# A change to a kernel

A Trainium2 kernel in raw Bass. Each change is traced through the code before it is run; then its result is given, and at the end why.

## The inputs

From the reference program:

~~~python
D_MODEL = 1024
BATCH = 1
SEQ = 1024
DEPTH = 1
CHUNK = 64
D_MLSTM = D_MODEL // 2
D_POOL = D_MODEL - D_MLSTM
N_HEADS = 4
HEAD_DIM = D_MLSTM // N_HEADS
CONV_WIDTH = 4
POOL_WINDOWS = (2, 4, 8, 16)
N_POOL_GROUPS = len(POOL_WINDOWS)
POOL_GROUP_DIM = D_POOL // N_POOL_GROUPS
N_EXPERT_GROUPS = 4
EXPERTS_PER_GROUP = 8
N_EXPERTS = N_EXPERT_GROUPS * EXPERTS_PER_GROUP
TOP_K = 2
D_EXPERT = D_MODEL // 2
MOE_BLOCK = 128
EPS = 1e-6
COL_U = 0
COL_V = COL_U + D_MLSTM
COL_O = COL_V + D_MLSTM
COL_I = COL_O + D_MLSTM
COL_F = COL_I + N_HEADS
COL_P = COL_F + N_HEADS
IN_COLS = COL_P + D_POOL
N_MIXERS = 3
N_HEADS_2 = 16
HEAD_DIM_2 = D_MODEL // N_HEADS_2
Q_BLOCK = 128
SG_CHUNK = 128
SG_WIDTH = D_MODEL
SG_GROUPS = 8
SG_GROUP_DIM = SG_WIDTH // SG_GROUPS
CONV_WIDTH_2 = 31
D_FF = 4 * D_MODEL
N_A = (DEPTH + 2) // N_MIXERS
N_B = (DEPTH + 1) // N_MIXERS
N_C = DEPTH // N_MIXERS
_drawn_inputs = setup_inputs
def setup_inputs(seed=0):
    out = dict(first_inputs(seed))
    for name, value in second_inputs(seed + 1).items():
        if name != "x":
            out[name + "_2"] = value
    return out
def setup_inputs(seed=0):
    import zlib
    import numpy as np
    out = dict(_drawn_inputs(seed))
    spreads = {}
    factors = {'b_igate': 200.0,
     'mlstm_norm_g': 3.845,
     'b_pool': 3.77,
     'b_router_group': 4.393,
     'b_router_expert': 4.141,
     'final_g': 2.733,
     'norm_mix_2': 7.982,
     'fox_q_norm_2': 8.0,
     'fox_k_norm_2': 8.0,
     'norm_mlp_2': 8.0}
    for name, (base, spread) in spreads.items():
        noise = np.random.default_rng([zlib.crc32(name.encode()), seed]).standard_normal(out[name].shape)
        drawn = base * np.exp(spread * noise) if base else spread * noise
        out[name] = jnp.asarray(drawn.astype(out[name].dtype))
    for name, factor in factors.items():
        out[name] = (out[name] * factor).astype(out[name].dtype)
    return out
~~~

## The kernel

This version passes the check below. Parts that the changes do not touch are left out, as marked.

~~~python
from contextlib import ExitStack
import concourse.bass as bass
from concourse import mybir
F32 = mybir.dt.float32
F32R = mybir.dt.float32r
I32 = mybir.dt.int32
U32 = mybir.dt.uint32
BF16 = mybir.dt.bfloat16
ALU = mybir.AluOpType
ACT = mybir.ActivationFunctionType
X = mybir.AxisListType.X
P = 128
S = 1024
D = 1024
TT = S // P
KT = D // P
HALF = 512
EPS = 1e-6
SHIFT_A, SCALE_A, GATE_A, SHIFT_F, SCALE_F, GATE_F = range(6)
# ... lines 20 to 31 left out
MAXB = S * 2 // P + NE
HF = 16
# ... lines 34 to 38 left out
def build(nc, a, out):
    top = ExitStack()
    with top:
        def sbuf(ctx, name, shape, dt=F32):
            return ctx.enter_context(nc.sbuf_tensor(name, shape, dt))
        sems = []
        def phase(f, *more, free=True):
            def sem(name):
                sems.append(nc.alloc_semaphore(name))
                return sems[-1]
            f(nc, a, sbuf, sem, psum, bank, ident, ones, mhalf, mods, *more)
            if free:
                nc.clear_and_free_semaphores(sems)
                nc.all_engine_barrier()
                sems.clear()
        psum = top.enter_context(nc.psum_tensor("psum", [P, 8, HALF], F32))
        bank = [psum[:, i, :] for i in range(8)]
        ident = sbuf(top, "ident", [P, P])
        ones = sbuf(top, "ones", [P, P])
        mhalf = sbuf(top, "minus_half", [P, 1])
        mods = nc.dram_tensor("modulation_rows", [12, D], F32, kind="Internal").ap()
        normed_dram = nc.dram_tensor("normed_rows", [S, D], F32, kind="Internal").ap()
        moe_dram = nc.dram_tensor("expert_rows", [MAXB * P, D], F32, kind="Internal").ap()
        f_dram = nc.dram_tensor("log_forget_sums", [HF, S], F32, kind="Internal").ap()
        heads_dram = nc.dram_tensor("heads_outputs", [D, S], F32, kind="Internal").ap()
        rows_dram = (nc.dram_tensor("decay_rows", [TT, HM * P], F32, kind="Internal").ap(),
                     nc.dram_tensor("inter_rows", [TT, HM * P], F32, kind="Internal").ap(),
                     nc.dram_tensor("state_decays", [1, TT * HM], F32, kind="Internal").ap())
        x1_dram = nc.dram_tensor("first_residual", [S, D], F32, kind="Internal").ap()
        x2_dram = nc.dram_tensor("second_residual", [S, D], F32, kind="Internal").ap()
        x3_dram = nc.dram_tensor("third_residual", [S, D], F32, kind="Internal").ap()
        parts = nc.dram_tensor("hidden_parts", [7, FF // (4 * P), P, 2, HALF], F32, kind="Internal").ap()
        stored = nc.alloc_semaphore("heads_stored")
        gated = nc.alloc_semaphore("w_out_gated")
        arena = (nc.sbuf_base + 31) // 32 * 32
        def place(name, kb, shape, dt=F32):
            return nc.alloc_sbuf_tensor_at(name, shape, dt, offset=arena + kb * 1024)
        grow = place("fox_gate_row", 34, [P, D])
        o_ahead = [place(f"fox_out_o_{k}", kb, [P, D]) for k, kb in enumerate((70, 78, 38, 46, 54, 62, 86))]
        w_ahead = [place(f"fox_w_out_{k}", kb, [P, D]) for k, kb in enumerate((74, 82, 42, 50, 58, 66))]
        with ExitStack() as xs:
# ... lines 80 to 93 stand in the diff
    w_in_pk = w_in.rearrange("(p k) n -> p k n", k=KT)
    DM = HM * P
    decay_dram, inter_dram, aprev_dram = rows_dram
    gl8, gm8, em8, oh, mem, io = chosen
    with ExitStack() as ctx:
# ... lines 99 to 138 left out
        xr = sgo
# ... lines 140 to 151 left out
        s_ma, s_ms, s_me, s_mw = [sem("m_" + n) for n in ("acc", "sums", "row", "stored")]
        s_x = [sem(f"y_x{n}") for n in range(4)]
        s_sq, s_e, s_rs, s_sc, s_h, s_tr, s_hh, s_hl = [sem("y_" + n) for n in
            ("square", "eps", "rstd", "scaled", "h", "turned", "h_high", "h_low")]
        idm = sem("y_ident")
        wq, wk = xr[:, 0, 0:DM].rearrange("p (h e) -> p h e", e=P), xr[:, 0, DM:2 * DM].rearrange("p (h e) -> p h e", e=P)
        wqT, wkT = xr[:, 1, 0:DM].rearrange("p (h e) -> p h e", e=P), xr[:, 1, DM:2 * DM].rearrange("p (h e) -> p h e", e=P)
# ... lines 159 to 161 left out
        r_z, r_abs, r_ln, r_ch, r_exp, r_st, r_tr, r_pk = [sem("g_" + n) for n in
            ("mask", "abs", "log", "chain", "exp", "stored", "turned", "columns")]
# ... lines 164 to 175 left out
        grow = wb[:, 1].rearrange("p k t -> p (k t)")
# ... lines 177 to 185 left out
        d_x, d_x1, d_xn = [[sem(f"d_{n}{u}") for u in range(2)] for n in ("x", "x1", "normed")]
# ... lines 187 to 207 left out
        def turned(t):
# ... lines 209 to 215 left out
        with nc.Block() as block:
            @block.sync
            def _(sp):
# ... lines 219 to 222 left out
                def x_tile(t):
# ... lines 224 to 226 left out
                    sp.dma_start(xr[:, t % 4, :], a["x"][0, t * P:(t + 1) * P, :]).then_inc(s_x[t % 4], 16)
# ... lines 228 to 259 left out
                sp.dma_start(spare[:, 3, :], a["norm1_g"].to_broadcast([P, D])).then_inc(s_gr, 16)
# ... lines 261 to 288 left out
                def rows(c):
                    if c >= 1:
                        sp.wait_ge(c_dl, 2 * c - 1)
                    sp.dma_start(negm, decay_dram[c:c + 1, :].to_broadcast([P, DM])).then_inc(d_neg, 16)
                    if c >= 1:
                        if c >= 2:
                            sp.wait_ge(c_qs, c - 1)
                        sp.dma_start(inter, inter_dram[c:c + 1, :].to_broadcast([P, DM])).then_inc(d_int, 16)
# ... lines 297 to 304 left out
                sp.dma_start(aprb[:], aprev_dram.to_broadcast([P, TT * HM])).then_inc(d_apr, 16)
                sp.wait_ge(s_lo, NT - 1)
                sp.dma_start(grow, mods[GATE_A:GATE_A + 1, :].to_broadcast([P, D])).then_inc(d_gate, 16)
# ... lines 308 to 312 left out
                sp.dma_start(shift2, mods[SHIFT_F:SHIFT_F + 1, :].to_broadcast([P, D])).then_inc(d_rows, 16)
# ... lines 314 to 320 left out
                sp.dma_start(scale2, mods[SCALE_F:SCALE_F + 1, :].to_broadcast([P, D])).then_inc(d_rows, 16)
                sp.wait_ge(o_wg, 8)
                sp.dma_start(gain2, a["norm2_g"].to_broadcast([P, D])).then_inc(d_rows, 16)
                sp.wait_ge(o_wl, 8)
                x_again(0)
                for i in range(1, TT + 2):
                    if i >= 2:
                        sp.wait_ge(n_x1, i - 1)
                        sp.dma_start(x1_dram[(i - 2) * P:(i - 1) * P, :], xt[:, i % 2, :]).then_inc(d_x1[i % 2], 16)
                    if 1 <= i < TT - 1:
                        rows(i + 1)
                    if i >= 2:
                        sp.wait_ge(n_xn, i - 1)
                        sp.dma_start(normed_dram[(i - 2) * P:(i - 1) * P, :], xn[:, i % 2, :]).then_inc(d_xn[i % 2], 16)
# ... lines 335 to 341 left out
            def _(pool):
                pool.memset(bt[:], 0.0).then_inc(z, 1)
                pool.memset(zrow[:], 0.0).then_inc(z, 1)
                pool.memset(ones[:], 1.0).then_inc(idm, 1)
                pool.memset(ident[:], 0.0).then_inc(idm, 1)
                pool.memset(mhalf[:], -0.5).then_inc(idm, 1)
# ... lines 348 to 354 left out
                for t in range(TT):
# ... lines 356 to 358 left out
                    pool.tensor_tensor(stat[:, t, 1:2], stat[:, t, 0:1], mhalf[:], ALU.pow).then_inc(s_rs, 1)
# ... lines 360 to 387 left out
                def decay_log(c):
# ... lines 389 to 392 left out
                    pool.tensor_tensor(d, by_head(negm), pk[:, c, 0, :].unsqueeze(2).to_broadcast([P, HM, P]), ALU.add).then_inc(c_dl, 1)
# ... lines 394 to 396 left out
                def skips(c):
# ... lines 398 to 400 left out
                    pool.tensor_tensor(b, u, pcol[:, 24:28].unsqueeze(2).to_broadcast([P, HM, P]), ALU.mult).then_inc(c_bp, 1)
# ... lines 402 to 404 left out
                    pool.tensor_tensor(o, o, pcol[:, 20:24].unsqueeze(2).to_broadcast([P, HM, P]), ALU.mult).then_inc(c_bp, 1)
                def gated_weights(n):
                    pool.wait_ge(d_wo[n], 16)
                    pool.tensor_tensor(wo_raw[n], wo_raw[n], grow, ALU.mult).then_inc(o_wg, 1)
# ... lines 409 to 441 left out
            def _(act):
# ... lines 443 to 456 left out
                def high(n):
# ... lines 458 to 625 left out
            def _(dve):
# ... lines 627 to 649 left out
                def low(n):
# ... lines 651 to 745 left out
                picks = [0]
# ... lines 747 to 770 left out
                for i in range(TT + 3):
                    y, n, lg = i - 1, i - 2, i - 3
                    b = n % 2
                    if 0 <= n < TT:
                        dve.wait_ge(o_mm, n + 1)
                        dve.wait_ge(d_x[b], 16 * (n // 2 + 1))
                        dve.tensor_tensor(xt[:, b, :], xt[:, b, :], psum[:, 5:7, :].rearrange("p b n -> p (b n)"), ALU.add).then_inc(n_x1, 1)
# ... lines 778 to 833 left out
                    if i < TT:
# ... lines 835 to 861 left out
                        dve.tensor_tensor(hn.rearrange("p (b h e) -> p b h e", b=2, h=2), num[:, :, :, 0:P],
                                          pairs(cst[:, 5, :]).unsqueeze(3).to_broadcast([P, 2, 2, P]), ALU.mult).then_inc(c_hn, 1)
# ... lines 864 to 866 left out
            def _(pe):
                def turn(t):
# ... lines 869 to 871 left out
                    if t >= 2:
                        pe.wait_ge(s_hl, t - 1)
                    for k in range(KT):
                        ins = pe.transpose(turned(t)[:, k, :], hrow[:, t % 2, k:D:KT], ident[:])
                    ins.then_inc(s_tr, 1)
# ... lines 877 to 924 left out
                pe.wait_ge(s_hl, 1)
# ... lines 926 to 931 left out
                pe.wait_ge(s_hl, 4)
# ... lines 933 to 940 left out
                pe.wait_ge(s_hl, TT)
# ... lines 942 to 995 left out
                for i in range(TT + 3):
# ... lines 997 to 1023 left out
                    if lg == TT - 1:
                        keep_busy(pe, bank[0], ident, 2)
                    if 0 <= lg < TT:
# ... lines 1027 to 1031 left out
                        pe.matmul(bank[7][:, 0:NG], ones[0:1, :], br[:], start=False, stop=True).then_inc(n_lg, 1)
                        if lg == TT - 1:
                            keep_busy(pe, bank[0], ident, 3)
# ... lines 1035 to 1056 left out
                    if n == 0:
                        keep_busy(pe, bank[7], ident, 2)
                    if n == TT - 1:
                        keep_busy(pe, bank[0], ident, 3)
# ... lines 1061 to 1073 left out
                    if i == 0:
                        pe.wait_ge(p_ev, 2 * HM)
                        keep_busy(pe, bank[7], ident, 6)
                    if i == 1:
                        keep_busy(pe, bank[7], ident, 3)
                    if i < TT:
                        pe.wait_ge(c_hn, i + 1)
# ... lines 1081 to 1087 stand in the diff
        bexp = sbuf(ctx, "block_expert", [1, MAXB], I32)
        npair = sbuf(ctx, "block_pairs", [1, 1], I32)
        WE = KT * DE
# ... lines 1091 to 1097 left out
        with ExitStack() as c2:
# ... lines 1099 to 1104 left out
            gg = sbuf(c2, "gated", [P, DE])
# ... lines 1106 to 1132 left out
            row = sbuf(c2, "slot_row_float", [P, 2, TT])
# ... lines 1134 to 1138 left out
            turned = psum[:, 0:2, :].rearrange("p b n -> p (b n)")
            s_ix, s_tr, s_hh, s_hl = [sem("b_" + n) for n in ("index", "turned", "h_high", "h_low")]
            s_wh, s_wl, s_us = [sem("b_" + n) for n in ("w_high", "w_low", "w_used")]
            s_sg, s_gg, s_gt, s_gh, s_gl, s_ob = [sem("b_" + n) for n in ("silu", "gated", "gatedT", "g_high", "g_low", "out_copied")]
            s_own, s_own2 = sem("b_carrier"), sem("b_carrier2")
            t_cz = sem("t_causal")
            t_gr, t_fg, t_wq = sem("t_row_vectors"), sem("t_row_gain"), sem("t_w_qkv")
            s_last = sem("b_last_stores")
            s_om = sem("b_out_scaled")
            grow = late[:, 0:D]
            w_pk = a["fox_w_in_2"][0].rearrange("(p k) n -> p k n", k=KT)
            s_x = [sem("b_gather0"), sem("b_gather1")]
            s_out = [sem("b_store0"), sem("b_store1")]
            t_c, t_cm, t_rk, t_ch, t_bt, t_be, t_np, t_row, t_oh, t_sl, t_st, t_go, t_ex, t_x1, t_tob = [sem("t_" + n) for n in
                ("consts", "before_mask", "ranks", "chain", "experts_turned", "block_experts", "pairs", "rows", "onehots", "slots", "slots_ready", "gate_in", "exps", "residual", "block_tokens")]
            HW_ = WE // 2
            def over(x, n):
                return x.unsqueeze(len(x.shape)).to_broadcast([*x.shape, n])
# ... lines 1157 to 1182 left out
            with nc.Block() as block:
                @block.sync
                def _(sp):
# ... lines 1186 to 1192 left out
                    sp.wait_ge(t_np, 1)
                    for s, kind in enumerate(("gate", "up")):
# ... lines 1195 to 1202 stand in the diff
                        with sp.If(e_now != e_before):
                            for kind in kinds:
# ... lines 1205 to 1223 left out
                    for g in range(3):
                        sp.dma_start(w_qkv[:, :, g * P:(g + 1) * P], w_pk[:, 0:4, g * D:g * D + P]).then_inc(t_wq, 16)
# ... lines 1226 to 1233 stand in the diff
                    pool.memset(before[:], 1.0).then_inc(t_cm, 1)
                    pool.wait_ge(t_cm, 2)
# ... lines 1236 to 1247 left out
                    for m in range(3):
                        if m == 2:
                            pool.wait_ge(t_np, 1)
                            pool.wait_ge(s_tr, 1)
                        pool.tensor_copy(idx[:, m % 2:m % 2 + 1], slots[:, m:m + 1]).then_inc(s_ix, 1)
                        pool.wait_ge(s_ix, m + 1)
                        pool.indirect_dma_start(xg[:, m % 2, :], None, normed_dram,
                                                bass.IndirectOffsetOnAxis(ap=idx[:, m % 2:m % 2 + 1], axis=0)).then_inc(s_x[m % 2], 16)
                    def gather(n, u, left):
                        if left >= 2:
                            v = 1 - u
                            pool.wait_ge(s_tr, n + 2)
# ... lines 1260 to 1262 left out
                            pool.indirect_dma_start(xg[:, v, :], None, normed_dram,
                                                    bass.IndirectOffsetOnAxis(ap=idx[:, v:v + 1], axis=0)).then_inc(s_x[v], 16)
                    def evacuate(n, u, left):
                        if left >= 1:
                            pool.wait_ge(s_ob, n + 2)
                            pool.tensor_tensor(ob[:, u, :], ob[:, u, :], grow, ALU.mult).then_inc(s_om, 1)
                        if left >= 2:
# ... lines 1270 to 1272 left out
                            pool.dma_start(moe_dram[bass.ds(n * P, P), :], ob[:, u, :]).then_inc(s_out[u], 16)
                    def step(n, u, left):
                        gather(n, u, left)
# ... lines 1276 to 1282 stand in the diff
                    pool.tensor_copy(idb[:], ident[:]).then_inc(t_cz, 1)
                    pool.wait_ge(t_cz, 2)
                    pool.affine_select(out=cf, in_=cf, compare_op=ALU.is_ge, fill=-NEG, base=0,
# ... lines 1286 to 1291 stand in the diff
                    for u in range(2):
                        pool.wait_ge(s_out[u], n_pairs * 16)
# ... lines 1294 to 1297 left out
                def _(pe):
                    pe.sem_inc(s_ob, 1)
                    def turn(u):
                        for k in range(KT):
                            ins = pe.transpose(bank[k // 4][:, (k % 4) * P:(k % 4 + 1) * P], xg[:, u, k:D:KT], ident[:])
                        ins.then_inc(s_tr, 1)
# ... lines 1304 to 1326 left out
                    keep_busy(pe, bank[7], ident, 5)
# ... lines 1328 to 1335 left out
                    keep_busy(pe, bank[7], ident, 5)
                    pe.wait_ge(s_x[0], 16)
                    turn(0)
                    keep_busy(pe, bank[7], ident, 2)
                    pe.wait_ge(s_hl, 1)
                    project(bank[2], 0, 0)
                    keep_busy(pe, bank[7], ident, 4)
# ... lines 1343 to 1348 left out
                    keep_busy(pe, bank[7], ident, 3)
                    def products(n, u, left):
                        if left >= 1:
                            pe.wait_ge(s_hl, n + 2)
# ... lines 1353 to 1358 left out
                        if left == 0:
                            keep_busy(pe, bank[7], ident, 2)
# ... lines 1361 to 1375 left out
                    keep_busy(pe, bank[7], ident, 5)
                @block.scalar
                def _(act):
                    def high_h(m):
                        act.wait_ge(s_tr, m + 1)
                        if not isinstance(m, int) or m >= 1:
                            act.wait_ge(s_hl, m)
                        act.activation(hTh[:].rearrange("p k t -> p (k t)"), turned, ACT.Copy).then_inc(s_hh, 1)
# ... lines 1384 to 1389 stand in the diff
                    act.wait_ge(s_us, 2)
                    act.activation(sg[:], bank[2], ACT.Silu).then_inc(s_sg, 1)
# ... lines 1392 to 1394 left out
                    def step(n, u, left):
# ... lines 1396 to 1416 left out
                        if left == 0:
                            act.wait_ge(s_om, n)
                            act.sem_inc(s_own2, 1)
                            act.dma_start(moe_dram[bass.ds(n * P - P, P), :], ob[:, 1 - u, :]).then_inc(s_last, 16)
                            act.wait_ge(s_ob, n + 2)
                            act.sem_inc(s_own2, 1)
                            act.dma_start(moe_dram[bass.ds(n * P, P), :], ob[:, u, :]).then_inc(s_last, 16)
# ... lines 1424 to 1426 left out
                def _(dve):
                    def low_h(m):
                        dve.wait_ge(s_hh, m + 1)
                        dve.tensor_tensor(hTl[:].rearrange("p k t -> p (k t)"), turned,
                                          hTh[:].rearrange("p k t -> p (k t)").bitcast(F32), ALU.subtract).then_inc(s_hl, 1)
                    def gated(m, s):
# ... lines 1433 to 1454 left out
                    link(dve.tensor_tensor(rank[:], bank[0][:, 0:TT * NE].rearrange("p (t e) -> p t e", e=NE), starts[:].unsqueeze(1).to_broadcast([P, TT, NE]), ALU.add))
                    dve.wait_ge(t_bt, 2)
                    dve.tensor_copy(bexp[:], bank[2][0:1, 0:MAXB]).then_inc(t_be, 1)
                    link(dve.tensor_tensor(t3[:], oh[:], rank[:].unsqueeze(1).to_broadcast([P, 2, TT, NE]), ALU.mult))
                    link(dve.tensor_reduce(row[:], t3[:], X, ALU.add))
                    link(dve.tensor_scalar(blk[:], row[:], 1.0 / P, 0.5 / P - 0.5, ALU.mult, ALU.add))
                    link(dve.tensor_scalar(blk[:], blk[:], WHOLE, None, ALU.add))
                    link(dve.tensor_scalar(blk[:], blk[:], WHOLE, float(P), ALU.subtract, ALU.mult))
                    dve.tensor_tensor(pos[:], row[:], blk[:], ALU.subtract).then_inc(t_row, 1)
                    dve.tensor_tensor(ohb[:], iblk[:].unsqueeze(1).unsqueeze(1).to_broadcast([P, 2, TT, MAXB]), over(blk[:], MAXB), ALU.is_equal).then_inc(t_oh, 1)
                    dve.wait_ge(t_row, 1)
                    for k in range(2):
                        dve.tensor_tensor(ohp[:, k], ipos[:].unsqueeze(1).to_broadcast([P, TT, P]), over(pos[:, k], P), ALU.is_equal).then_inc(t_oh, 1)
# ... lines 1468 to 1473 left out
                    dve.tensor_copy(rows_i[:], row[:]).then_inc(t_ch, 1)
# ... lines 1475 to 1481 left out
                    link(dve.reciprocal(gate2[:, :, 0], er[:]))
                    link(dve.tensor_tensor(gate2[:, :, 1], gate2[:, :, 0], ed[:], ALU.mult))
# ... lines 1484 to 1486 left out
                    gated(0, 1)
                    low_h(1)
                    split_low(dve, "gate", 2, 0)
                    def step(n, u, left):
# ... lines 1491 to 1498 left out
                        if left >= 1:
                            gated(n + 1, up_at(n + 1))
                        if left >= 2:
                            split_low(dve, "gate", gate_at(n + 2), 1 - u, (0,))
# ... lines 1503 to 1509 stand in the diff
                    over_blocks(dve, step)
def keep_busy(pe, out, ident, n):
    for _ in range(n):
        ins = pe.matmul(out.rearrange("p (j t) -> p j t", t=P), ident[:], ident[:].unsqueeze(1).to_broadcast([P, HALF // P, P]), start=True, stop=True)
    return ins
def split_mm(pe, out, stationary, moving, start, stop):
    (sh, sl), (mh, ml) = stationary, moving
# ... lines 1517 to 1523 stand in the diff
        hTh = sbuf(outer, "fox_hT_high", [P, KT, S], F32R)
        hTl = sbuf(outer, "fox_hT_low", [P, KT, S], F32R)
        with ExitStack() as c2:
# ... lines 1527 to 1546 left out
            F = late[:, 0:2 * S].rearrange("p (h s) -> p h s", h=2)
            pe_ = late[:, 2 * S:2 * S + 11 * P]
            po_ = late[:, 2 * S + 11 * P:2 * S + 26 * P]
            o = late[:, 2 * S + 26 * P:3 * S + 26 * P]
# ... lines 1551 to 1559 left out
            qs.append(sbuf(c2, "q_stacked_odd", [P, 2, S], F32R))
            kh.append(sbuf(c2, "k_high_twice_odd", [P, 2, S], F32R))
            kl.append(sbuf(c2, "k_low_odd", [P, 2, S], F32R))
# ... lines 1563 to 1573 stand in the diff
            s_wf, s_wfh, s_wfl, s_lz, s_ft, s_fx, s_fa, s_fe, s_fl, s_fm, s_fs, s_fst = [sem("v_" + n) for n in
                ("wforget", "high", "low", "logits", "turned", "rows", "abs", "exp", "ln", "log_forget", "sums", "stored")]
            s_la = sem("v_last")
            turned = [psum[:, b:b + 2, :].rearrange("p b (k t) -> p (b k) t", t=P) for b in (0, 2)]
# ... lines 1578 to 1612 left out
            with nc.Block() as block:
                @block.sync
                def _(sp):
# ... lines 1616 to 1621 left out
                    def forget(i, h):
                        if i >= 1:
                            sp.wait_ge(s_add, 16 * (i - 1) + 8 * h + 8)
                        sp.dma_start(F[:, h, :], f_dram[2 * i + h:2 * i + h + 1, :].to_broadcast([P, S])).then_inc(s_f[h], 16)
                    def residual(t):
                        if t >= 3:
                            sp.wait_ge(s_tr, t - 2)
                        sp.dma_start(xr[t % 3], x1_dram[t * P:(t + 1) * P, :]).then_inc(s_x1[t % 3], 16)
                    def forget_half(c):
                        at = slice(c * HALF, (c + 1) * HALF)
                        sp.wait_ge(s_fs, c + 1)
                        sp.dma_start(f_dram[:, at], fr[:, 1, :]).then_inc(s_fst, 16)
# ... lines 1634 to 1636 left out
                        for h in range(2):
                            sp.dma_start(F[:, h, at], f_dram[h:h + 1, at].to_broadcast([P, HALF])).then_inc(s_f[h], 16)
                    def store(t):
                        sp.wait_ge(s_xo, t + 1)
                        sp.dma_start(x2_dram[t * P:(t + 1) * P, :], zr[:, t % 2, :]).then_inc(s_xs[t % 2], 16)
# ... lines 1642 to 1668 left out
                    for i in range(PAIRS):
# ... lines 1670 to 1675 left out
                        if i == PAIRS - 1:
                            sp.wait_ge(s_pj, 2 * NT)
                            sp.dma_start(grow[:], mods[6 + GATE_A:7 + GATE_A, :].to_broadcast([P, D])).then_inc(s_wa, 16)
                            for k in range(6):
                                sp.dma_start(w_ahead[k][:], w_out[k * P:(k + 1) * P, :]).then_inc(s_wa, 16)
                            sp.wait_ge(s_st, 16 * (PAIRS - 1))
                            for k in range(7):
                                sp.dma_start(o_ahead[k][:], o_dram[k * P:(k + 1) * P, :]).then_inc(s_ah, 16)
                        sp.wait_ge(s_o, 8 * i + 8)
                        sp.dma_start(o_dram[i * P:(i + 1) * P, :], o[:]).then_inc(s_st, 16)
                    sp.wait_ge(s_ah, 112)
                @block.gpsimd
                def _(pool):
                    def gather(t):
                        if t >= 2:
                            pool.wait_ge(s_x2, t - 1)
                        for k, r in enumerate((r0, r1)):
                            pool.indirect_dma_start(r[:, t % 2, :], None, moe_dram,
                                                    bass.IndirectOffsetOnAxis(ap=rows_i[:, k, t:t + 1], axis=0)).then_inc(s_g[k][t % 2], 16)
                    def rstd(t):
# ... lines 1696 to 1701 left out
                        pool.tensor_tensor(stat[:, t, 2:4], stat[:, t, 0:2], mhalf[:].to_broadcast([P, 2]), ALU.pow).then_inc(s_rt, 1)
                    def root(m):
# ... lines 1704 to 1708 left out
                        pool.tensor_tensor(ss[:, m % 2, :], ss[:, m % 2, :], mhalf[:].to_broadcast([P, 8]), ALU.pow).then_inc(s_rq, 1)
                    def clear_even():
                        pool.memset(kl[0][:].bitcast(F32), 0.0).then_inc(s_c, 1)
                    def clear_odd():
                        for u in range(2):
                            pool.wait_ge(s_xs[u], 16 * (TT // 2))
                        pool.memset(kl[1][:].bitcast(F32), 0.0).then_inc(s_kz, 1)
# ... lines 1716 to 1743 left out
                        root(n // 2 + 3)
                        root(n // 2 + 4)
# ... lines 1746 to 1756 stand in the diff
                        if c >= 1:
                            pe.wait_ge(s_fx, c)
# ... lines 1759 to 1761 left out
                    def project(q, ks):
# ... lines 1763 to 1767 left out
                        if i == 0:
                            pe.wait_ge(s_hl, t + 1)
# ... lines 1770 to 1779 left out
                    def logits(n, u):
# ... lines 1781 to 1785 left out
                        if j == 0:
                            pe.wait_ge(s_hl, TT)
# ... lines 1788 to 1798 left out
                        pe.matmul(bank[b + c // HALF][:, m - P:m], idb[:], cm[:], start=False, stop=True).then_inc(s_lg, 1)
# ... lines 1800 to 1836 left out
                    def turn_batch(m):
# ... lines 1838 to 1843 left out
                        pe.wait_ge(s_qn, m + 1)
                        for x in range(2):
# ... lines 1846 to 1854 stand in the diff
                    turn_rows(2)
                    keep_busy(pe, bank[7], ident, 1)
                    project(1, range(0, 8))
                    turn_rows(3)
                    keep_busy(pe, bank[7], ident, 2)
# ... lines 1860 to 2014 left out
                def _(act):
# ... lines 2016 to 2040 left out
                    def copy_out(n):
# ... lines 2042 to 2045 left out
                        if g == 0 and h == 0 and i >= 1:
                            act.wait_ge(s_st, 16 * i)
# ... lines 2048 to 2083 left out
                    def out_rows(t):
                        act.wait_ge(s_rt, t + 1)
                        act.wait_ge(s_xn, t + 1)
                        act.activation(zr[:, t % 2, :], zr[:, t % 2, :], ACT.Copy, scale=stat[:, t, 2:3]).then_inc(s_xo, 1)
                    def high_rows(t):
                        act.wait_ge(s_tr, t + 1)
                        act.activation(hTh[:, :, t * P:(t + 1) * P], turned[t % 2], ACT.Copy).then_inc(s_hh, 1)
                    def square_joined(t):
# ... lines 2092 to 2094 left out
                        act.activation(junk[:], xr[t % 3], ACT.Square, scale=D ** -0.5, accum_out=stat[:, t, 0:1]).then_inc(s_sq1, 1)
# ... lines 2096 to 2105 left out
                    def high_forget():
                        act.wait_ge(s_wf, 32)
# ... lines 2108 to 2113 stand in the diff
                    square_joined(1)
                    square_final(1)
# ... lines 2116 to 2287 left out
                def _(dve):
# ... lines 2289 to 2292 left out
                    def forgotten(n, u):
# ... lines 2294 to 2306 left out
                        dve.tensor_tensor_reduce(probs(n, u), psum[:, b:b + 2, :].rearrange("p b n -> p (b n)")[:, 0:width], F[:, h, 0:width],
# ... lines 2308 to 2349 left out
                    def normed(m):
# ... lines 2351 to 2354 left out
                        dve.tensor_tensor(at, at, ss[:, m % 2, :].unsqueeze(2).to_broadcast([P, 8, DH]), ALU.mult).then_inc(s_qn, 1)
                    def low_batch(m):
# ... lines 2357 to 2365 left out
                        if m == 4:
                            dve.wait_ge(s_kz, 1)
# ... lines 2368 to 2373 left out
                    def first_result(t):
# ... lines 2375 to 2377 left out
                        dve.scalar_tensor_tensor(xr[t % 3], r0[:, t % 2, :], gate2[:, t, 0:1], xr[t % 3], ALU.mult, ALU.add).then_inc(s_mg, 1)
                    def second_result(t):
                        dve.wait_ge(s_g[1][t % 2], 16 * (t // 2) + 16)
                        dve.wait_ge(s_mg, t + 1)
                        dve.scalar_tensor_tensor(xr[t % 3], r1[:, t % 2, :], gate2[:, t, 1:2], xr[t % 3], ALU.mult, ALU.add).then_inc(s_x2, 1)
                    def final_scaled(t):
# ... lines 2384 to 2386 left out
                        dve.tensor_tensor(zr[:, t % 2, :], xr[t % 3], final, ALU.mult).then_inc(s_z, 1)
                    def low_rows(t):
                        dve.wait_ge(s_hh, t + 1)
                        dve.tensor_tensor(hTl[:, :, t * P:(t + 1) * P], turned[t % 2], hTh[:, :, t * P:(t + 1) * P].bitcast(F32), ALU.subtract).then_inc(s_hl, 1)
# ... lines 2391 to 2399 stand in the diff
                            dve.wait_ge(s_fst, 16 * c)
                        dve.tensor_scalar(fr[:, 0, :], bank[7][0:HF, :], fb[:], None, ALU.add).then_inc(s_fx, 1)
# ... lines 2402 to 2419 left out
                        dve.wait_ge(s_gain, 64)
                        dve.tensor_scalar(gq[:, 2:3], gq[:, 0:1], -DH ** -0.5, None, ALU.mult).then_inc(s_gn, 1)
# ... lines 2422 to 2427 stand in the diff
                    final_scaled(0)
                    first_result(1)
# ... lines 2430 to 2436 stand in the diff
                    second_result(2)
                    low_weights(1)
                    low_forget()
                    final_scaled(2)
# ... lines 2441 to 2453 stand in the diff
                    final_scaled(4)
                    first_result(5)
# ... lines 2456 to 2458 left out
                    sums(0)
                    final_scaled(5)
# ... lines 2461 to 2472 stand in the diff
                    v_low(3)
# ... lines 2474 to 2486 stand in the diff
                    forget_abs(0)
                    low_batch(0)
# ... lines 2489 to 2493 left out
                    normed(2)
# ... lines 2495 to 2501 left out
                    normed(3)
# ... lines 2503 to 2533 left out
                    normed(4)
# ... lines 2535 to 2561 left out
                    normed(5)
# ... lines 2563 to 2699 left out
def fox_out_mlp(nc, a, sbuf, sem, psum, bank, ident, ones, mhalf, mods, place, x2_dram, o_dram, x3_dram, parts, s_st, s_wg, grow, o_ahead, w_ahead, out):
# ... lines 2701 to 2720 left out
    xr = [place(f"x3_rows{i}", kb, [P, D]) for i, kb in enumerate((70, 74, 78, 58))]
# ... lines 2722 to 2800 left out
        before = [b for b in range(c) if bank_of(b) == bank_of(c)]
        return before[-1] if before else None
    def unit_before(i):
        before = [b for b in range(i) if unit_bank[b] == unit_bank[i]]
# ... lines 2805 to 2808 left out
        at = slice(t * P, (t + 1) * P)
# ... lines 2810 to 2863 left out
    with nc.Block() as block:
# ... lines 2865 to 3426 left out
        def _(dve):
            def gated(k):
# ... lines 3429 to 3458 left out
            def low_unit(kind, t, i):
                high, low = unit_dest(kind, t)
# ... lines 3461 to 3467 left out
            def low_part(n, p):
# ... lines 3469 to 3472 left out
                high = ring[slot_of(c)][:, 0]
                dve.tensor_tensor(ring[slot_of(c)][:, 1], part(n, p), high.bitcast(F32), ALU.subtract).then_inc(s_al, 1)
            def low_sum(n, p):
# ... lines 3476 to 3479 left out
                high = ring[slot_of(c)][:, 0]
# ... lines 3481 to 3744 left out
~~~

## The check

Each version is built for the chip and then run in the instruction-level simulator with its race detector on. The run must end, and the outputs must be finite and agree with the reference within bounds. A version can fail by a data race, a semaphore race, a deadlock, NaN or inf, wrong values, a read of memory that it has not written, or a refusal by the build. The simulator fills memory that was never written with NaN and refuses most reads of bytes that still belong to an earlier tile.

## Change 1, to the kernel above

~~~diff
--- before.py
+++ after.py
@@ -80,14 +80,17 @@
             chosen = (sbuf(xs, "group_logits", [P, TT, 8]), sbuf(xs, "group_max", [P, TT, 8]), sbuf(xs, "expert_max", [P, TT, 8]),
                       sbuf(xs, "expert_onehot", [P, 2, TT, NE], BF16), sbuf(xs, "membership", [P, TT, NE], BF16), sbuf(xs, "iota_32", [P, NE]))
             phase(mixer, x1_dram, normed_dram, moe_dram, rows_dram, chosen)
+            late_at = (nc.sbuf_base + 31) // 32 * 32
             late = sbuf(xs, "late_rows", [P, LATE])
+            picks = nc.alloc_sbuf_tensor_at("shift_picks", [32 + KT, D], F32R, offset=late_at + 12 * D)
+            shift_parts = nc.alloc_sbuf_tensor_at("shift_parts", [32 + KT, P], F32R, offset=late_at + 24 * D + 4 * P)
             rows_i = sbuf(xs, "slot_rows", [P, 2, TT], I32)
             gate2 = sbuf(xs, "token_gates", [P, TT, 2])
             w_qkv = sbuf(xs, "w_qkv", [P, KT // 2, 3 * P])
             idb = sbuf(xs, "ident_bf16", [P, P], BF16)
             cm = sbuf(xs, "causal_bf16", [P, P], BF16)
-            phase(moe, x1_dram, normed_dram, moe_dram, late, rows_i, gate2, w_qkv, idb, cm, chosen)
-            phase(attention, x1_dram, moe_dram, x2_dram, f_dram, heads_dram, late, rows_i, gate2, w_qkv, idb, cm, stored, gated, grow, o_ahead, w_ahead, free=False)
+            phase(moe, x1_dram, normed_dram, moe_dram, late, rows_i, gate2, w_qkv, idb, cm, chosen, picks)
+            phase(attention, x1_dram, moe_dram, x2_dram, f_dram, heads_dram, late, rows_i, gate2, w_qkv, idb, cm, stored, gated, grow, o_ahead, w_ahead, picks, shift_parts, free=False)
         phase(fox_out_mlp, place, x2_dram, heads_dram, x3_dram, parts, stored, gated, grow, o_ahead, w_ahead, out)
 def mixer(nc, a, sbuf, sem, psum, bank, ident, ones, mhalf, mods, x1_dram, normed_dram, moe_dram, rows_dram, chosen):
     w_in = a["w_in"][0]
@@ -1081,7 +1084,7 @@
                         for h in range(HM):
                             ins = pe.transpose(bank[2][:, h * P:(h + 1) * P], hn[:, h * P:(h + 1) * P], ident[:])
                         ins.then_inc(c_h, 1)
-def moe(nc, a, sbuf, sem, psum, bank, ident, ones, mhalf, mods, x1_dram, normed_dram, moe_dram, late, rows_i, gate2, w_qkv, idb, cm, chosen):
+def moe(nc, a, sbuf, sem, psum, bank, ident, ones, mhalf, mods, x1_dram, normed_dram, moe_dram, late, rows_i, gate2, w_qkv, idb, cm, chosen, picks):
     gl8, gm8, em8, oh, mem, io = chosen
     with ExitStack() as ctx:
         slots = sbuf(ctx, "slots", [P, MAXB + 1], I32)
@@ -1195,8 +1198,9 @@
                         sp.wait_ge(s_wl, 2 * s + 2)
                         load(sp, kind, e1)
                     for n, row in enumerate((mods[GATE_F:GATE_F + 1, :], a["final_g"].rearrange("(o n) -> o n", o=1), a["norm_mix_2"],
-                                             mods[6 + SHIFT_A:7 + SHIFT_A, :], mods[6 + SCALE_A:7 + SCALE_A, :])):
-                        sp.dma_start(late[:, n * D:(n + 1) * D], row.to_broadcast([P, D])).then_inc(t_gr, 16)
+                                             mods[6 + SCALE_A:7 + SCALE_A, :])):
+                        at = n + n // 3
+                        sp.dma_start(late[:, at * D:(at + 1) * D], row.to_broadcast([P, D])).then_inc(t_gr, 16)
                     def expert(m):
                         return sp.value_load(bexp[0:1, bass.ds(m, 1)], min_val=0, max_val=NE - 1)
                     def follow(kinds, at, e_before, e_now):
@@ -1226,8 +1230,11 @@
                     sp.wait_ge(t_fg, 2)
                     for t in range(2):
                         sp.dma_start(late[:, (4 + t) * D:(5 + t) * D], x1_dram[t * P:(t + 1) * P, :]).then_inc(t_x1, 16)
+                    sp.wait_ge(t_cz, 5)
+                    for r in (0, 32):
+                        sp.dma_start(late[:, 6 * D + r:6 * D + r + KT], mods[6 + SHIFT_A:7 + SHIFT_A, :].rearrange("o (p k) -> (o p) k", k=KT)).then_inc(t_x1, 16)
                     sp.wait_ge(t_wq, 48)
-                    sp.wait_ge(t_x1, 32)
+                    sp.wait_ge(t_x1, 64)
                 @block.gpsimd
                 def _(pool):
                     pool.memset(onesb[:], 1.0).then_inc(t_cm, 1)
@@ -1276,7 +1283,7 @@
                         evacuate(n, u, left)
                     for u in range(2):
                         pool.dma_start(moe_dram[u * P:u * P + 1, :], x1_dram[0:1, :]).then_inc(s_out[u], 16)
-                    pool.wait_ge(t_gr, 80)
+                    pool.wait_ge(t_gr, 64)
                     pool.tensor_tensor(late[:, 4 * D:5 * D], late[:, 4 * D:5 * D], late[:, 2 * D:3 * D], ALU.mult).then_inc(t_fg, 1)
                     cf = late[:, 6 * D:6 * D + P]
                     pool.memset(cf, 0.0).then_inc(t_cz, 1)
@@ -1286,6 +1293,8 @@
                                        pattern=[[-1, P]], channel_multiplier=1).then_inc(t_cz, 1)
                     pool.wait_ge(t_cz, 3)
                     pool.tensor_copy(cm[:], cf).then_inc(t_cz, 1)
+                    pool.wait_ge(t_cz, 4)
+                    pool.memset(late[:, 6 * D:6 * D + 32 + KT], 0.0).then_inc(t_cz, 1)
                     pool.wait_ge(t_fg, 1)
                     pool.tensor_tensor(late[:, 2 * D:3 * D], late[:, 2 * D:3 * D], late[:, 4 * D:5 * D], ALU.add).then_inc(t_fg, 1)
                     n_pairs = over_blocks(pool, step)
@@ -1384,6 +1393,8 @@
                     act.wait_ge(t_go, 2)
                     act.activation(gex[:], gex[:], ACT.Exp).then_inc(t_ex, 1)
                     act.activation(ed[:], ed[:], ACT.Exp).then_inc(t_ex, 1)
+                    for r, n in ((0, 32), (32, KT)):
+                        act.activation(picks[r:r + n, :].rearrange("p (k t) -> p k t", t=P), ident[r:r + n, r:r + KT].unsqueeze(2).to_broadcast([n, KT, P]), ACT.Copy)
                     split_high(act, "gate", 0, 0, 0)
                     high_h(0)
                     split_high(act, "up", 0, 1, 1)
@@ -1503,7 +1514,7 @@
                             low_h(n + 2)
                             split_low(dve, "gate", gate_at(n + 2), 1 - u, (1,))
                         if left == 0:
-                            dve.wait_ge(t_gr, 80)
+                            dve.wait_ge(t_gr, 64)
                             dve.wait_ge(s_us, down_at(n, left) * 2 + 2)
                             dve.wait_ge(s_out[u], n * 8 + (16 - 8 * u))
                             dve.tensor_tensor(ob[:, u, :], psum[:, 5:7, :].rearrange("p b n -> p (b n)"), grow, ALU.mult).then_inc(s_ob, 1)
@@ -1517,7 +1528,7 @@
     pe.matmul(out, sh, mh, start=start, stop=False)
     pe.matmul(out, sh, ml, start=False, stop=False)
     return pe.matmul(out, sl, mh, start=False, stop=stop)
-def attention(nc, a, sbuf, sem, psum, bank, ident, ones, mhalf, mods, x1_dram, moe_dram, x2_dram, f_dram, o_dram, late, rows_i, gate2, w, idb, cm, s_st, s_wg, grow, o_ahead, w_ahead):
+def attention(nc, a, sbuf, sem, psum, bank, ident, ones, mhalf, mods, x1_dram, moe_dram, x2_dram, f_dram, o_dram, late, rows_i, gate2, w, idb, cm, s_st, s_wg, grow, o_ahead, w_ahead, picks, shift_parts):
     w_pk = a["fox_w_in_2"][0].rearrange("(p k) n -> p k n", k=KT)
     w_out = a["fox_w_out_2"][0]
     with ExitStack() as outer:
@@ -1563,11 +1574,13 @@
             pTh = sbuf(c2, "probsT_high", [P, 2, HALF], F32R)
             pTl = sbuf(c2, "probsT_low", [P, 2, HALF], F32R)
             rows = (slice(0, DH), slice(DH, P))
-            final, fgain, fshift = [late[:, n * D:(n + 1) * D] for n in range(1, 4)]
+            final, fgain = [late[:, n * D:(n + 1) * D] for n in range(1, 3)]
+            shift_cols = late[:, 6 * D:6 * D + 32 + KT]
             xr = (late[:, 4 * D:5 * D], late[:, 5 * D:6 * D], x3rd[:])
             s_mg, s_x2, s_z, s_sq1, s_sq2, s_v1, s_v2, s_rt = [sem("j_" + n) for n in
                 ("first_result", "second_residual", "final_scaled", "square", "squares", "eps", "second_eps", "rstd")]
-            s_xn, s_sh, s_tr, s_hh, s_hl, s_xo, s_kz = [sem("j_" + n) for n in ("normed", "shifted", "turned", "high", "low", "out", "zeroed")]
+            s_xn, s_tr, s_hh, s_hl, s_xo, s_kz = [sem("j_" + n) for n in ("normed", "turned", "high", "low", "out", "zeroed")]
+            s_ct, s_ch, s_cl = sem("j_shift_turned"), sem("j_shift_high"), sem("j_shift_low")
             s_g = [[sem(f"j_gather{k}{u}") for u in range(2)] for k in range(2)]
             s_x1 = [sem(f"j_x1_{u}") for u in range(3)]
             s_xs = [sem("j_store0"), sem("j_store1")]
@@ -1746,11 +1759,15 @@
                 @block.tensor
                 def _(pe):
                     def turn_rows(t):
-                        pe.wait_ge(s_sh, t + 1)
+                        if t == 0:
+                            pe.wait_ge(s_cl, 1)
                         if t >= 2:
                             pe.wait_ge(s_hl, t - 1)
+                        for hf in range(2):
+                            pe.matmul(bank[2 * (t % 2) + hf], shift_parts[:], picks[:, hf * HALF:(hf + 1) * HALF], start=True, stop=False)
+                        pe.wait_ge(s_xn, t + 1)
                         for k in range(KT):
-                            ins = pe.transpose(turned[t % 2][:, k, :], xr[t % 3][:, k:D:KT], ident[:])
+                            ins = pe.matmul(turned[t % 2][:, k, :], xr[t % 3][:, k:D:KT], ident[:], start=False, stop=k % 4 == 3, is_transpose=True)
                         ins.then_inc(s_tr, 1)
                     def turn_forget(c):
                         pe.wait_ge(s_lz, 4 * c + 4)
@@ -1846,9 +1863,10 @@
                             for u in range(2):
                                 ins = pe.transpose(bank[5 + z % 2][:, (2 * x + u) * P:(2 * x + u + 1) * P], qk[:, 2 * (m % 2) + u, x * P:(x + 1) * P], ident[:])
                         ins.then_inc(s_t, 1)
-                    keep_busy(pe, bank[7], ident, 15)
+                    pe.transpose(bank[6][0:32 + KT, 0:P], shift_cols, ident[:]).then_inc(s_ct, 1)
+                    keep_busy(pe, bank[7], ident, 14)
                     turn_rows(0)
-                    keep_busy(pe, bank[7], ident, 5)
+                    keep_busy(pe, bank[7], ident, 4)
                     project(0, range(0, 8))
                     keep_busy(pe, bank[7], ident, 1)
                     turn_rows(1)
@@ -2108,6 +2126,8 @@
                         for m in range(2):
                             ins = act.activation(wh[:, 4 * m:4 * m + 4, W3:W3 + HF], wf[:, 4 * m:4 * m + 4, :], ACT.Copy)
                         ins.then_inc(s_wfh, 1)
+                    act.wait_ge(s_ct, 1)
+                    act.activation(shift_parts[:], bank[6][0:32 + KT, 0:P], ACT.Copy).then_inc(s_ch, 1)
                     high_weights(0)
                     square_joined(0)
                     square_final(0)
@@ -2391,9 +2411,6 @@
                     def scaled_rows(t):
                         dve.wait_ge(s_rt, t + 1)
                         dve.scalar_tensor_tensor(xr[t % 3], zr[:, t % 2, :], stat[:, t, 3:4], fgain, ALU.mult, ALU.mult).then_inc(s_xn, 1)
-                    def shifted_rows(t):
-                        dve.wait_ge(s_xn, t + 1)
-                        dve.tensor_tensor(xr[t % 3], xr[t % 3], fshift, ALU.add).then_inc(s_sh, 1)
                     def forget_rows(c):
                         dve.wait_ge(s_ft, c + 1)
                         if c >= 1:
@@ -2422,6 +2439,8 @@
                     def gated(k):
                         dve.wait_ge(s_wa, 112)
                         dve.tensor_tensor(w_ahead[k][:], w_ahead[k][:], grow[:], ALU.mult).then_inc(s_wg, 1)
+                    dve.wait_ge(s_ch, 1)
+                    dve.tensor_tensor(shift_parts[32:32 + KT, :], bank[6][32:32 + KT, 0:P], shift_parts[32:32 + KT, :].bitcast(F32), ALU.subtract).then_inc(s_cl, 1)
                     low_weights(0)
                     first_result(0)
                     second_result(0)
@@ -2430,7 +2449,6 @@
                     second_result(1)
                     final_scaled(1)
                     scaled_rows(0)
-                    shifted_rows(0)
                     first_result(2)
                     scaled_rows(1)
                     low_rows(0)
@@ -2441,13 +2459,10 @@
                     first_result(3)
                     second_result(3)
                     final_scaled(3)
-                    shifted_rows(1)
                     scaled_rows(2)
-                    shifted_rows(2)
                     scaled_rows(3)
                     low_rows(1)
                     v_low(0)
-                    shifted_rows(3)
                     query_gain()
                     first_result(4)
                     second_result(4)
@@ -2461,12 +2476,10 @@
                     scaled_rows(4)
                     normed(0)
                     first_result(6)
-                    shifted_rows(4)
                     scaled_rows(5)
                     v_low(2)
                     low_rows(3)
                     second_result(6)
-                    shifted_rows(5)
                     final_scaled(6)
                     first_result(7)
                     low_rows(4)
@@ -2474,13 +2487,11 @@
                     second_result(7)
                     scaled_rows(6)
                     final_scaled(7)
-                    shifted_rows(6)
                     low_rows(5)
                     v_low(4)
                     sums(1)
                     forget_rows(0)
                     scaled_rows(7)
-                    shifted_rows(7)
                     low_rows(6)
                     normed(1)
                     v_low(5)
~~~

### Trace

1. Hunks in order.
- build: `picks` [40, 1024] F32R at byte `late_at + 12*D`; `shift_parts` [40, 128] F32R at `late_at + 24*D + 4*P`; both alias `late`.
- moe takes `picks`.
- moe SP: four row loads, `at = n + n//3`, `t_gr`.
- moe SP: wait `t_cz` 5, two DMAs into `late[:, 6D+r : 6D+r+8]`, `t_x1` 32 to 64.
- moe Pool: `t_gr` 80 to 64.
- moe Pool: wait `t_cz` 4, memset of `late[:, 6D:6D+40]`.
- moe ACT: two Copy activations fill `picks` from `ident`, no semaphore.
- moe DVE: `t_gr` 80 to 64.
- attention: signature; `fshift` and `s_sh` go; `shift_cols`, `s_ct`, `s_ch`, `s_cl` arrive.
- PE `turn_rows`: two `start=True` matmuls into banks 0/1 or 2/3, then transposes with `start=False`; waits `s_cl`, `s_xn`.
- PE: transpose of `shift_cols` into bank 6; `keep_busy` counts lowered.
- ACT: bank 6 to `shift_parts`. DVE: low part in rows 32..39. `shifted_rows` and its eight calls go.

2. Addresses. Byte 12*D is element 3D, so `picks` covers `late[:, 3D:4D]`, the old `fshift` slot. Byte 24*D + 512 is element 6D+128, so `shift_parts` covers elements 6D+128..6D+255, just past `cf` (6D..6D+127). In attention the old names of `late` are `F` 0..2047, `pe_` 2048..3455, `po_` 3456..5375, `o` 5376..6399. `o` reaches 6400, so `shift_parts` fits. `picks` lies under `pe_`/`po_`, and `shift_parts` and `shift_cols` lie under `o`.

3. Row loads. n = 0,1,2,3 gives at = 0,1,2,4; slot 3 is not written. Four DMAs of 16 give 64, matching both new waits. Scale stays in slot 4 and gain in slot 2, as Pool's `t_fg` lines read them.

4. `t_cz` count. memset `cf` 1, copy `idb` 2, `affine_select` 3, copy `cm` 4, new memset 5. The wait on 4 puts the memset after the read of `cf`. SP waits 5 before writing columns 0..7 and 32..39. The two DMAs are disjoint, with 32-byte contiguous runs. `t_x1` totals 4 × 16 = 64 and SP waits for the full value. The phase barrier then orders these writes before PE's read in attention.

5. `picks` in moe. Does another moe access touch slot 3? With the DMA gone, the printed lines use slots 0, 2, 4, 5 and 6 only. ACT writes partitions 0..31 and 32..39, disjoint, both starting at quadrant boundaries. `ident` dates from the mixer phase. Rows 0..7 give δ(p,k), rows 8..31 are zero, rows 32..39 give δ(p−32,k). The two activations carry no increment, but later ACT instructions do (`s_hh`, `s_sg`), and `all_engine_barrier()` stands between them and PE's first read. All 40 × 1024 elements are written under the name `picks`.

6. `shift_parts`. `shift_cols[p, k] = shift[8p+k]` for columns 0..7 and 32..39, zero between. The transpose puts this in bank 6 rows 0..39 and raises `s_ct`. ACT waits, writes all 40 rows as F32R, raises `s_ch`. DVE waits `s_ch`, so its read of bank 6 follows ACT's read, and rows 32..39 become full minus high. One input is PSUM, one SBUF, both at partition 32. PE waits `s_cl` 1 at t = 0, before any later PE use of bank 6 (`bank[5 + z % 2]` in `turn_batch`). `keep_busy` writes bank 7 only.

7. The seed matmul. out[p, (k,t)] = Σ_r parts[r,p]·picks[r,k,t] = high + low = shift[8p+k]. The transpose of `xr[:, k:D:KT]` gives row p = feature 8p+k, so indices agree. `turned[u]` maps k to bank b + k//4, and `picks[:, hf*512:]` holds k = 4hf..4hf+3, which matches. Output is 512 columns, one bank; both operands are F32R, start at partition 0 and span 40 rows.

8. Does a transpose with `start=False` add onto the seed? The Trainium skill, "PSUM — Partial Sum Buffer", states that a matmul without `first_mm` adds where the written-bit is set, that any matmul sets the bits of its columns, and that only a transpose of 1- or 2-byte elements never accumulates. `xr` and `ident` are fp32. The seed has M = 128 and 512 columns, so every bit in the bank is set. Each transpose adds into its own 128 columns. `stop` falls on k = 3 and k = 7, the last write to each bank. The same page has matmuls starting and completing in program order, so seed precedes sum.

9. Bank reuse by the seed. t = 0 uses banks 0,1 after the barrier; t = 1 uses banks 2,3. t = 2 waits `s_hl` 1, which is `low_rows(0)`, itself after `s_hh` 1, so both readers of banks 0,1 are done. t = 7 waits `s_hl` 6, `low_rows(5)`, for banks 2,3. The seed sits after that wait, where the old transposes began. It now precedes the data wait by one step; whether `project` shares these banks is not printed, and its writes are in PE order either way.

10. Waits lost with `shifted_rows(t)`. Each had `dve.wait_ge(s_xn, t + 1)`. PE now waits `s_xn` t+1 directly, closing the read of `xr`. SP's `residual` waits `s_tr` t−2 and `out_rows` waits `s_xn`, both unchanged. Is a same-engine hazard on DVE uncovered? `scaled_rows(t)` reads `zr[:, t%2]` and writes `xr[t%3]`. `final_scaled(t+2)` overwrites that `zr` slot, but in the old order `final_scaled(3)` already came before `shifted_rows(1)`, so that wait never guarded it; the slot must also wait for `store(t)`, which follows `s_xo` and thus `s_xn`. `first_result(t+3)` needs the reload of `xr`, behind `s_tr`. Its wait lines are left out.

11. Later writers over the aliases. The last read of `picks` and `shift_parts` is in `turn_rows(7)`. `fshift` was last read at `shifted_rows(7)`, slightly earlier. Probabilities go out in `forgotten`, which reads logits; `logits` at j = 0 waits `s_hl` TT, after `turn_rows(7)` finished. `copy_out` writes `o` from results of those probabilities, later still. The definition of `probs` and any other user of that range are not printed. No printed line reads slot 3 under the name `late` before rewriting it.

12. Deadlock. ACT first waits `s_ct`, raised by PE's first instruction. DVE first waits `s_ch`. PE then waits `s_cl`, then `s_xn` 1, which needs nothing more from PE. In moe, Pool reaches `t_cz` 5 needing only `t_gr` 64, issued by SP earlier than its wait, just as `t_fg` 2. Two semaphores are added net.

13. Weighing. Counts, addresses, indices and waits all close. The riskiest new access is the fp32 transpose adding onto the seed, closed by `start=True` on the full-bank seed matmul; next is the reuse of `late` over `picks`, closed by `pe.wait_ge(s_hl, TT)`. Remaining risk lies in builder checks on `is_transpose=True` with `start=False`, and in the aliased names. The version is expected to pass.

Verdict before the run: it passes the check (chance of passing: 66 in 100).

### Result

The version passed the check. It also gave the right result on a Trainium2 chip.

## Why change 1 passed

A near version failed with a data race:

~~~text
RaceCondition: Serialization hazard (Pool instruction with Q7 core 2 reading SBUF partitions 32-47 then Pool instruction with Q7 core 0 reading SBUF partitions 32-47): the earlier instruction completes at semaphore $126 >= 32 and engine Pool has only waited for $126 >= 16 when the current instruction issues; two Q7 cores both reading, or both writing, the same 16 SBUF partitions at the same time can corrupt data and hang the Pool engine (seen on trn2 hardware). Make the Pool engine wait for the earlier instruction's completion before it issues the current one.
Earlier instruction:
[cut]
~~~

From that version to this one (the hunks that bear on the fault; one other is left out):

~~~diff
--- before.py
+++ after.py
@@ -1296,7 +1296,4 @@
                     pool.wait_ge(t_cz, 4)
                     pool.memset(late[:, 6 * D:6 * D + 32 + KT], 0.0).then_inc(t_cz, 1)
-                    for r, n in ((0, 32), (32, KT)):
-                        pool.tensor_copy(picks[r:r + n, :].rearrange("p (k t) -> p k t", t=P),
-                                         ident[r:r + n, r:r + KT].unsqueeze(2).to_broadcast([n, KT, P])).then_inc(t_cz, 1)
                     pool.wait_ge(t_fg, 1)
                     pool.tensor_tensor(late[:, 2 * D:3 * D], late[:, 2 * D:3 * D], late[:, 4 * D:5 * D], ALU.add).then_inc(t_fg, 1)
@@ -1397,4 +1394,6 @@
                     act.activation(gex[:], gex[:], ACT.Exp).then_inc(t_ex, 1)
                     act.activation(ed[:], ed[:], ACT.Exp).then_inc(t_ex, 1)
+                    for r, n in ((0, 32), (32, KT)):
+                        act.activation(picks[r:r + n, :].rearrange("p (k t) -> p k t", t=P), ident[r:r + n, r:r + KT].unsqueeze(2).to_broadcast([n, KT, P]), ACT.Copy)
                     split_high(act, "gate", 0, 0, 0)
                     high_h(0)
~~~

The shift now enters through PSUM. `turn_rows` seeds each bank with `pe.matmul(..., shift_parts[:], picks[...], start=True, stop=False)`, and the fp32 transposes add on with `start=False`. By the Trainium skill, "PSUM — Partial Sum Buffer", `first_mm` clears the written-bits of the whole bank and a matmul without it adds where the bit is set. The 512-column seed sets every bit. The chip run gave the right result.

The weakest place was the filling of `picks`. The near version did it with two `pool.tensor_copy` calls and no Pool wait tied to them. The rule comes from the message: two Q7 cores must not both read the same 16 partitions at once, so Pool must wait for the earlier instruction's completion. Cores count from the operand's start partition, so core 0 reading partitions 32-47 fits only the copy with `r = 32`. The earlier instruction is cut from the message. Its counts, 32 against 16, step by 16 like a DMA completion, so it is likely a Pool-issued DMA, such as a gather reading `idx`, and not the first copy, which covers partitions 0..31.

This version writes `picks` with `act.activation(..., ACT.Copy)`, so no Q7 core is involved, and `all_engine_barrier()` precedes PE's read. The added Pool memset starts at partition 0, behind `pool.wait_ge(t_cz, 4)`.

The trace in hindsight. Steps 7 and 8 decided it: the full-bank `start=True` seed, then fp32 transposes that add. Step 5 closed the ACT fill of `picks` through the barrier, but never noted that the engine choice avoids the Q7 hazard.

Step 6 says "`keep_busy` writes bank 7 only". That holds for the calls printed in attention; the mixer has `keep_busy(pe, bank[0], ident, 2)`. The finding is unaffected. Step 5 lists slots 0, 2, 4, 5 and 6 only, but the `final_g` load (`n = 1`, `at = 1`) writes slot 1 as well; slot 3 is still untouched by the printed lines. Step 10 says the lost wait "never guarded" the `zr` slot. That is shown only for t = 1: `shifted_rows(0)` did stand before `final_scaled(2)`, and `shifted_rows(4)` before `final_scaled(6)`, so the finding rests on the left-out waits of `final_scaled`. Step 12 says Pool needs only `t_gr` 64 to reach `t_cz` 5, but Pool first waits for `t_np` 1 and `s_tr` 1 among others. No deadlock follows, because SP's `sp.wait_ge(t_fg, 2)` already waited for a later Pool instruction.

Steps 9, 10 and 11 rested on left-out lines: the banks of `project`, the waits of `first_result` and `final_scaled`, the definition of `probs`. The pass settles the doubts of step 13: the build accepts `is_transpose=True` with `start=False` and the aliased names, and the chip run confirms the accumulation.

To carry over. When a change adds a compute instruction on a partition slice that does not start at 0, check its engine: on Pool the cores count from the start partition, so where it and an earlier Pool instruction have two different Q7 cores both reading, or both writing, the same 16 partitions, it needs a wait on the earlier instruction's completion or an explicit drain. When a transpose is to add onto PSUM, check that it is fp32 with `start=False`, that matmuls have already set the written-bits of all its columns in that bank, and that nothing has cleared them since (a later `start=True` on any columns of that bank on its quadrants does).
